# A change to a kernel

A Trainium2 kernel in raw Bass. Each change is traced through the code before it is run; then its result is given, and at the end why.

## The inputs

From the reference program:

~~~python
D_MODEL = 1024
BATCH = 1
SEQ = 512
DEPTH = 1
PLE_DIM = 256
HEAD_DIM = 64
D_CONF = 3 * D_MODEL // 8
D_SHORT = 3 * D_MODEL // 8
D_POOL = D_MODEL - D_CONF - D_SHORT
D_IN = 2 * D_CONF + 3 * D_SHORT + D_POOL
IN_SPLITS = tuple(int(v) for v in np.cumsum([D_CONF, D_CONF, D_SHORT, D_SHORT, D_SHORT]))
CONF_KERNEL = 31
SHORT_KERNEL = 3
POOL_WINDOWS = (2, 4, 8, 16)
N_POOL_GROUPS = len(POOL_WINDOWS)
POOL_GROUP = D_POOL // N_POOL_GROUPS
N_EXPERTS = 32
TOP_K = 4
D_EXPERT = D_MODEL
SWIGLU_LIMIT = 7.0
SWIGLU_ALPHA = 1.702
MOE_BLOCK = 128
LN_EPS = 1e-5
DEEPNORM_ALPHA = float((2 * DEPTH) ** 0.25)
DEEPNORM_BETA = float((8 * DEPTH) ** -0.25)
ATTN_WIDTH = D_MODEL // 2
ATTN_HEADS = 8
ATTN_HEAD_DIM = ATTN_WIDTH // ATTN_HEADS
DILATED_PAIRS = ((128, 1), (512, 4), (2048, 16))
ATTN_BLOCK = 128
ROPE_THETA = 10000.0
HGRN_WIDTH = D_MODEL - ATTN_WIDTH
HGRN_EXPAND = 128
HGRN_HEADS = HGRN_WIDTH // HGRN_EXPAND
HGRN_CHUNK = 16
NORM_EPS = 1e-6
def setup_inputs(seed=0):
    out = dict(first_inputs(seed))
    for name, value in second_inputs(seed + 1).items():
        if name != "x":
            out[name + "_2"] = value
    return out
def setup_inputs(seed=0):
    import zlib
    import numpy as np
    out = dict(_drawn_inputs(seed))
    spreads = {}
    factors = {'conv_a_b': 2.698,
     'ln_a_b': 3.908,
     'router_b': 2.71,
     'b_gate_up': 7.932,
     'b_down': 5.238,
     'norm1_w_2': 4.296,
     'hgrn_norm_w_2': 6.846,
     'norm2_w_2': 13.47,
     'final_norm_w_2': 7.444}
    for name, (base, spread) in spreads.items():
        noise = np.random.default_rng([zlib.crc32(name.encode()), seed]).standard_normal(out[name].shape)
        drawn = base * np.exp(spread * noise) if base else spread * noise
        out[name] = __import__('jax').numpy.asarray(drawn.astype(out[name].dtype))
    for name, factor in factors.items():
        out[name] = (out[name] * factor).astype(out[name].dtype)
    return out
~~~

## The kernel

This version passes the check below. Parts that the changes do not touch are left out, as marked.

~~~python
from contextlib import ExitStack
import numpy as np
import concourse.bass as bass
from concourse import mybir
ALU = mybir.AluOpType
ACT = mybir.ActivationFunctionType
AX = mybir.AxisListType
F32 = mybir.dt.float32
F32R = mybir.dt.float32r
I32 = mybir.dt.int32
U32 = mybir.dt.uint32
P = 128
S = 512
# ... lines 14 to 22 left out
E = 32
# ... lines 24 to 30 left out
CAP = 96
BLOCKS = (S * TOPK + E * (CAP - 1)) // CAP
TABLE = BLOCKS + 4
LEAST_BLOCKS = -(-S * TOPK // CAP)
MAX_PER_EXPERT = -(-S // CAP)
META = 64
NB_META = 57
META_T = META - 1
META_LAST = META - 2
CHUNKS = 2
ROUNDS = 3
GU_PIECES = 8
PIECES = 12
ORDER = [0, 1, 10, 11, 2, 3, 4, 5, 6, 7, 8, 9]
PLACE = [ORDER.index(i) for i in range(PIECES)]
# ... lines 46 to 66 left out
CH = 4096
# ... lines 68 to 83 left out
for _name, _n in (("conv_a_w", NC_T * CONV_A), ("conv_a_b", NC_T), ("ln_a_g", NC_T), ("ln_a_b", NC_T),
                  ("conv_b_w", NC_T * CONV_B), ("pool_scale", 2), ("ln1_g", KT), ("ln1_b", KT),
                  ("norm1", KT), ("norm2", KT), ("hg_norm", HG_HEADS), ("lb", 2 * HG_HEADS),
                  ("eps", 2), ("expert", 1)):
# ... lines 88 to 99 left out
    def wait(self, but=0):
        self.eng.wait_ge(self.sem, self.base + self.n - but)
def build(nc, a):
    ctx = ExitStack()
    with ctx:
# ... lines 105 to 109 left out
        with ExitStack() as alias:
            ring_r = [alias.enter_context(nc.sbuf_tensor(f"ring_r{n}", [P, w], F32R)) for n, w in enumerate(parts)]
# ... lines 112 to 124 left out
        meta = sb("meta", [1, META], I32)
# ... lines 126 to 131 left out
        def ring_at(at, n, of=None):
# ... lines 133 to 141 left out
        before = cst[:, 2 * P:3 * P]
        xT = v(0, KT * S).rearrange("p (k t) -> p k t", k=KT)
        x_hi = ring_at(5 * CH, KT * S, ring_r).rearrange("p (k t) -> p k t", k=KT)
        x_lo = ring_at(4 * CH, KT * S, ring_r).rearrange("p (k t) -> p k t", k=KT)
# ... lines 146 to 158 left out
        AV, AG, CG, BV, BG, PL = [0, 2, 4], [1, 3, 5], [6, 8, 10], [7, 9, 11], [14, 15, 16], [12, 13]
# ... lines 160 to 187 left out
        bias_row = v(4096, 4 * 512)[CAP:CAP + 1, :]
# ... lines 189 to 198 left out
        raw_w = [ring_at(n * HW, HW) for n in range(PIECES)]
        w_lo = [ring_at(n * HW, HW, ring_r) for n in range(PIECES)]
# ... lines 201 to 252 left out
        on = c2[:, 2 * S:6 * S].rearrange("p (j c) -> p j c", j=TT)
# ... lines 254 to 277 left out
        names = """xT_in consts_in xtok_in start_in ln_rows_in late_in table_zeroed h_out scattered y_out z_ready z_evac
# ... lines 279 to 282 left out
            idx_kept tok_kept rows_in bias_in bias_spread seeded hi_done lo_done used gate_done
            sig_done act_ready xt_ready x_hi x_lo turned act_hi act_lo y_copied row_sel_ready sums_ready c2_in s2_ready x2_ready ss_ready
            un_ready unT_ready uT_done_a uT_done_v p_ready p_evac hsig_ready rot_done fK_ready lv_ready lv_upd
            lv_copied asum_ready p_evac_v vt_ready vt_evac o_ready o_evac ostd_ready on_ready oT_ready
            hmix_ready sc_ready sc_done e2_ready pn_ready pt_ready pt_evac pv_ready pv_evac o2_ready h3_ready
            u2T_hi u2T_lo f_ready fs_ready f_evac fhi_done flo_done kt_hi kt_lo fd_ready
            out_ready out_written pool_waited dve_steps pool_steps moe_dve lb_ready
             q_ready""".split()
        s = {n: sem(n) for n in names}
        chunk_in = [sem(f"chunk_in{n}") for n in range(RING)]
        raw_in = [sem(f"raw_in{n}") for n in range(PIECES)]
        sum_in = [sem(f"sum_in{n}") for n in range(TT)]
        swap_in = [sem(f"swap_in{n}") for n in range(2)]
        pre_used = {3: ("z_ready", 4), 4: ("z_ready", 8), 5: ("z_ready", 8), 6: ("z_ready", 12), 7: ("z_ready", 17),
                    8: ("z_ready", 17), 9: ("mix_ready", 2 * TT)}
        post_used = [("p_ready", 2 * (h + 1)) for h in range(10)] + [("vt_ready", 4)]
        assert len(post_used) == HALVES - RING2
        def chunk_cols(n):
            return {4: KT * P, 9: 2 * D}.get(n, CH)
        def chunk(eng, n):
            q = PRE_SLOT[n]
            eng.wait_ge(chunk_in[q], 16 * PRE_SLOT[0:n + 1].count(q))
            return slot(q)
        def after(b, s):
            return b * PIECES + (s + 1)
        def landed(eng, b, s):
            i = ORDER[s]
            eng.wait_ge(raw_in[i], b * 16 if i >= 10 else b * 16 + 16)
        def pair(first, s):
            return {1: 2, 4: 3, 5: 1}.get(s, s % PAIRS) if first else s % PAIRS
        def counted(edge, s):
            return 3 if edge and s in (1, 2) else 1
        def at_cols(h, q, t, n):
            if t == q * P:
                at = (h * TT + q) * P
            else:
                at = HG_HEADS * S + h * (AT_HEAD - S) + AT_ROW[q] - q * P + t - (q + 1) * P
            return AT[:, at:at + n]
        def half_in(eng, h):
            q = h % RING2
            eng.wait_ge(chunk_in[q], 16 * (PRE_SLOT.count(q) + h // RING2 + 1))
        def out_rows(eng, n):
            q = 2 - n
            eng.wait_ge(chunk_in[q], 16 * (PRE_SLOT.count(q) + len(range(q, HALVES, RING2)) + 1))
            return slot(q).rearrange("p (k c) -> p k c", k=KT)
        def bdn_bank(g):
            return bank[3] if g == 6 else bank[5 * (g % 2)]
        def xt_bank(b, q):
            return bank[6 + q] if isinstance(b, int) and b == 0 else bank[4 + q]
        def ffn_used(f):
            return 2 * f + 2 if f < FFN_T else 2 * FFN_T + (f - FFN_T) + 1
        block = ctx.enter_context(nc.Block())
        @block.sync
        def _(sp):
            x_rows = a["xT"].rearrange("p (k t) -> p k t", k=KT)
            sp.dma_start(xT[:, 0:2, :], x_rows[:, 0:2, :]).then_inc(s["start_in"], 16)
            sp.dma_start(slot(0)[:, 0:CH // 4], a["wd"][0, :, 0:CH // 4]).then_inc(s["start_in"], 16)
            sp.dma_start(xT[:, 2:KT, :], x_rows[:, 2:KT, :]).then_inc(s["xT_in"], 16)
            sp.dma_start(slot(0)[:, CH // 4:CH // 2], a["wd"][0, :, CH // 4:CH // 2]).then_inc(s["xT_in"], 16)
            sp.dma_start(slot(0)[:, CH // 2:CH], a["wd"][0, :, CH // 2:CH]).then_inc(chunk_in[0], 16)
            for n in range(1, PRE):
                if n == 2:
                    sp.wait_ge(s["consts_in"], 16 * 9)
                if n in pre_used:
                    sp.wait_ge(s[pre_used[n][0]], pre_used[n][1])
                sp.dma_start(slot(PRE_SLOT[n])[:, 0:chunk_cols(n)], a["wd"][n, :, 0:chunk_cols(n)])\
                  .then_inc(chunk_in[PRE_SLOT[n]], 16)
            sp.wait_ge(s["meta_ready"], 3)
            T = sp.value_load(meta[0:1, META_T:META_T + 1], min_val=LEAST_BLOCKS, max_val=BLOCKS)
# ... lines 352 to 360 stand in the diff
                    elif i == 6:
                        sp.wait_ge(s["plep_ready"], 2 * TT)
                    elif i == 7:
                        sp.wait_ge(s["bdn_ready"], 2 * TT)
                    elif i == 8:
# ... lines 366 to 371 stand in the diff
            sp.dma_start(rowvec[:, D:2 * D], a["rows"][3:4, :].broadcast_to([P, D])).then_inc(s["ln_rows_in"], 16)
            def more_loads(b):
                with sp.If(b[0] < T):
                    block_loads(b[0], False)
                    if b[1:]:
                        more_loads(b[1:])
            with sp.Fori(1, BLOCKS, ROUNDS) as b:
                more_loads([b + q for q in range(ROUNDS)])
            for n in range(HALVES):
                if n < RING2:
                    sp.wait_ge(s["used"], last * PIECES + (PLACE[2 * n + 1] + 1))
                else:
                    sp.wait_ge(s[post_used[n - RING2][0]], post_used[n - RING2][1])
                sp.dma_start(p_raw[n % RING2], a["wp"][n]).then_inc(chunk_in[n % RING2], 16)
                if n == 1:
                    sp.wait_ge(s["y_out"], last * 16)
                    for i in range(TT):
                        sp.dma_start(acc[:, i, :], sum_dram[i * P:(i + 1) * P, :]).then_inc(sum_in[i], 16)
                if n == 2:
                    sp.wait_ge(s["used"], last * PIECES + (PLACE[7] + 1))
                    sp.dma_start(token_row[0:CAP, :], a["tokens"].broadcast_to([CAP, S])).then_inc(s["late_in"], 16)
                    sp.dma_start(c2[:, S:4 * S], a["c2"]).then_inc(s["c2_in"], 16)
                    sp.dma_start(lmask, a["lmask"].rearrange("p (l s) -> p l s", l=8)).then_inc(s["c2_in"], 16)
            for n in range(2):
                sp.wait_ge(s["vt_ready"], 4 + 4 * n)
                sp.dma_start(slot(2 - n), a["wo"][n]).then_inc(chunk_in[2 - n], 16)
            for f in range(FFN_HALVES):
                if f == 0:
                    sp.wait_ge(s["vt_ready"], 8)
                elif f == 2:
                    sp.wait_ge(s["sc_done"], HEADS * TT)
                    sp.wait_ge(s["oT_ready"], TT)
                elif f >= FRAW:
                    sp.wait_ge(s["flo_done"], HALVES + WO_PARTS + f - FRAW + 1)
                sp.dma_start(fraw_w[f % FRAW], a["wf"][f]).then_inc(chunk_in[3 + f % FRAW], 16)
                if f == 2 * FRAW:
                    sp.wait_ge(s["o2_ready"], 2 * TT)
                    sp.dma_start(rowvec[:, 0:D], a["rows"][4:5, :].broadcast_to([P, D])).then_inc(s["ln_rows_in"], 16)
            for i in range(TT - 1):
                sp.wait_ge(s["out_ready"], i + 1)
                sp.dma_start(a["out"][i * P:(i + 1) * P, :], outt[:, i, :]).then_inc(s["out_written"], 16)
            for n in range(2):
                part = slice(n * 512, (n + 1) * 512)
                sp.wait_ge(s["out_ready"], TT + n)
                sp.dma_start(a["out"][(TT - 1) * P:TT * P, part], outt[:, TT - 1, part]).then_inc(s["out_written"], 16)
            sp.wait_ge(s["out_written"], 16 * (TT + 1))
        @block.gpsimd
        def _(pool):
            step = Steps(pool, s["pool_steps"])
            places_row = places[0:CAP, :, :].rearrange("p n o -> p (n o)")
            step.mark(pool.memset(upad[:, :, 0:CONV_A - 1], 0.0))
            step.mark(pool.memset(cpad[:, :, 0:CONV_B - 1], 0.0))
            step.mark(pool.memset(ppad[:, :, 0:POOL_PAD], 0.0))
            pool.memset(pwin[:, :, 0:POOL_PAD], 0.0).then_inc(s["pads_ready"], 1)
            pool.dma_start(slot_dram.rearrange("(p n) o -> p (n o)", p=CAP).bitcast(I32), a["table0"]).then_inc(s["table_zeroed"], 16)
            pool.wait_ge(s["ln_rows_in"], 32)
            for i in range(TT):
                pool.wait_ge(s["hn_ready"], TT)
                pool.tensor_tensor(acc[:, i, :], hn[:, i, :], rowvec[:, 0:D], ALU.mult).then_inc(s["h_ready"], 1)
                pool.wait_ge(s["h_ready"], 2 * i + 1)
                pool.tensor_tensor(acc[:, i, :], acc[:, i, :], rowvec[:, D:2 * D], ALU.add).then_inc(s["h_ready"], 1)
                pool.wait_ge(s["h_ready"], 2 * i + 2)
                pool.dma_start(h_dram[i * P:(i + 1) * P, :], acc[:, i, :]).then_inc(s["h_out"], 16)
            pool.wait_ge(s["table_zeroed"], 16)
            pool.wait_ge(s["dest_ready"], 1)
            for i in range(TT):
                for k in range(TOPK):
                    c = i * TOPK + k
                    pool.indirect_dma_start(slot_dram, bass.IndirectOffsetOnAxis(ap=dest[:, c:c + 1], axis=0),
                                            pairs[:, 4 * c:4 * c + 4], None).then_inc(s["scattered"], 16)
            pool.wait_ge(s["scattered"], 16 * TT * TOPK)
            pool.dma_start(places_row, slot_dram.rearrange("(p n) o -> p (n o)", p=CAP)).then_inc(s["idx_in"], 16)
            pool.wait_ge(s["idx_in"], 16)
            pool.wait_ge(s["h_out"], 16 * TT)
            pool.wait_ge(s["meta_ready"], 3)
            T = pool.value_load(meta[0:1, META_T:META_T + 1], min_val=LEAST_BLOCKS, max_val=BLOCKS)
            def wait_counted(name, value):
                pool.wait_ge(s[name], value)
                pool.sem_inc(s["pool_waited"], 1)
            def gather(b):
                pool.tensor_copy(idx_tok[0:CAP, :], places[0:CAP, bass.ds(b, 1), 1]).then_inc(s["tok_kept"], 1)
                wait_counted("tok_kept", b + 1)
# ... lines 454 to 460 stand in the diff
                pool.partition_broadcast(bias_wide, bias_row).then_inc(s["bias_spread"], 1)
            def keep_rows(b):
                pool.tensor_copy(idx_row[0:CAP, :], places[0:CAP, bass.ds(b, 1), 0]).then_inc(s["idx_kept"], 1)
                pool.tensor_copy(gate_cur[0:CAP, :], places[0:CAP, bass.ds(b, 1), 2].bitcast(F32)).then_inc(s["idx_kept"], 1)
            def rows_out(b):
                wait_counted("y_copied", b * 2 + 2)
                wait_counted("idx_kept", b * 2 + 2)
                pool.indirect_dma_start(sum_dram, bass.IndirectOffsetOnAxis(ap=idx_row[0:CAP, :], axis=0),
                                        y_sb[0:CAP, :], None, bounds_check=S + CAP - 1, compute_op=ALU.add)\
# ... lines 470 to 481 stand in the diff
            for i in range(TT):
                if i == TT - 1:
                    pool.wait_ge(s["pleg_ready"], 2 * TT)
                    step(pool.memset(spare_cols.bitcast(F32), 0.0))
                if i == 0:
                    wait_counted("rows_in", 16)
                    spread_bias(0, True)
                pool.wait_ge(s["bdn_done"], 2 * i + 2)
                pool.dma_start(sum_dram[i * P:(i + 1) * P, :], acc[:, i, :]).then_inc(s["sum_begun"], 16)
            block_pool(0, True)
            pool.wait_ge(s["sum_begun"], 16 * TT)
            def more_pool(b):
                with pool.If(b[0] < T):
                    block_pool(b[0], False)
                    if b[1:]:
                        more_pool(b[1:])
            with pool.Fori(1, BLOCKS, ROUNDS) as b:
                more_pool([b + q for q in range(ROUNDS)])
            def head_queries(h):
                lo = (h % 2) * DH
                other = DH - lo
                if h < 2:
                    pool.wait_ge(s["rot_done"], 1 if h == 0 else 8)
                    step(pool.memset(q_only[h][other:other + DH, :], 0.0))
                else:
                    pool.wait_ge(s["sc_ready"], TT * (h - 1))
                pool.tensor_copy(q_only[h % 2][lo:lo + DH, :], qkT[lo:lo + DH, h // 2, :]).then_inc(s["q_ready"], 1)
            for h in range(HEADS):
                head_queries(h)
        @block.scalar
        def _(act):
            act.wait_ge(s["start_in"], 32)
            act.dma_start(par[:, :], a["par"]).then_inc(s["consts_in"], 16)
            act.dma_start(cst[:, :], a["cst"]).then_inc(s["consts_in"], 16)
            act.dma_start(invcnt, a["invcnt"].rearrange("p (i t) -> p i t", i=2)).then_inc(s["consts_in"], 16)
            act.dma_start(poolw[:, :, :], a["poolw"].rearrange("p (i t) -> p i t", i=2)).then_inc(s["consts_in"], 16)
            act.dma_start(rw[:, :, :], a["rw"].rearrange("p (k e) -> p k e", k=KT)).then_inc(s["consts_in"], 16)
            act.dma_start(rb[:, :], a["rb"].broadcast_to([P, E])).then_inc(s["consts_in"], 16)
            act.dma_start(eiota[:, :], a["eiota"].broadcast_to([P, E])).then_inc(s["consts_in"], 16)
            act.dma_start(pairs[:, :].bitcast(I32), a["pairs"]).then_inc(s["consts_in"], 16)
            act.dma_start(blockid[:, :], a["blockid"].broadcast_to([P, META])).then_inc(s["consts_in"], 16)
            def z_hi(c):
                chunk(act, c)
                act.activation(zw_hi[c], zw_raw[c], ACT.Copy).then_inc(s["zhi_done"], 1)
            act.wait_ge(s["xT_in"], 32)
            act.activation(x_hi[:, 0:KT // 2, :], xT[:, 0:KT // 2, :], ACT.Copy).then_inc(s["zhi_done"], 1)
            act.activation(x_hi[:, KT // 2:KT, :], xT[:, KT // 2:KT, :], ACT.Copy).then_inc(s["zhi_done"], 1)
            z_hi(1)
            for j in range(17):
                dst = ppad[:, j - PL[0], POOL_PAD:PP] if j in PL else z[:, j, :]
                if j == PL[0]:
                    act.wait_ge(s["pads_ready"], 1)
                act.wait_ge(s["z_ready"], j + 1)
                act.activation(dst, bank[j % 4][:, :], ACT.Sigmoid if j in AG else ACT.Copy).then_inc(s["z_evac"], 1)
                if j in (1, 5, 9):
                    z_hi(2 + (j - 1) // 4)
            act.dma_start(hn, a["xtok"].rearrange("p (i d) -> p i d", i=TT)).then_inc(s["xtok_in"], 16)
            for r in range(2):
                act.dma_start(rowvec[:, r * D:(r + 1) * D], a["rows"][r:r + 1, :].broadcast_to([P, D]))\
                   .then_inc(s["ln_rows_in"], 16)
            for rows in WO_ROWS:
                for n in range(2):
                    chunk(act, 5 + n)
                    act.activation(wo_hi[n][:, rows], wo_raw[n][:, rows], ACT.Copy).then_inc(s["zhi_done"], 1)
            def mix_hi(k):
                act.activation(mixT_hi[k], mixT[k], ACT.Copy).then_inc(s["zhi_done"], 1)
# ... lines 548 to 575 left out
            act.wait_ge(s["router_ready"], 1)
            act.activation(lgT[0:E, :], bank[0][0:E, :], ACT.Copy).then_inc(s["lgT_ready"], 1)
            act.wait_ge(s["e_ready"], 1)
            act.activation(gate[:, :, :], gate[:, :, :], ACT.Exp).then_inc(s["e_ready"], 1)
            def split_hi(b, s_, first=False, end=None):
                landed(act, b, s_)
                if end is not None:
                    act.wait_ge(s["used"], after(end, PIECES + s_ - 4))
                elif not first or s_ >= 8:
                    act.wait_ge(s["used"], after(b, s_ - 4))
                elif s_ == 1:
                    act.wait_ge(s["plep_ready"], 2 * TT)
                    act.wait_ge(s["ple_evac"], 6)
                elif s_ == 4:
                    act.wait_ge(s["bdn_ready"], 2 * TT)
                elif s_ == 5:
                    act.wait_ge(s["ple_evac"], 2 * TT)
                elif s_ == 6:
                    act.wait_ge(s["used"], after(0, 1))
                elif s_ == 7:
                    act.wait_ge(s["used"], after(0, 4))
                act.activation(w_hi[pair(first, s_)], raw_w[ORDER[s_]], ACT.Copy)\
                   .then_inc(s["hi_done"], counted(first or end is not None, s_))
            def ple_gate(g):
                act.wait_ge(s["pleg_ready"], g + 1)
                if g >= 4:
                    act.wait_ge(s["ple_evac"], g - 3)
                act.activation(sgate[g % 4], bank[1 + g % 2][:, :], ACT.Sigmoid)
                act.wait_ge(s["plep_ready"], g + 1)
                act.activation(pproj[g % 4], bank[3 + g % 2][:, :], ACT.Copy).then_inc(s["ple_parts"], 1)
            act.wait_ge(s["h_ready"], 2 * TT)
            act.wait_ge(s["hnT_ready"], KT)
            def gathered_hi(b):
                act.wait_ge(s["xt_ready"], b + 1)
                for q in range(2):
                    ins = act.activation(xT_hi[:, 4 * q:4 * q + 4, 0:CAP],
                                         xt_bank(b, q)[:, 0:4 * CAP].rearrange("p (k s) -> p k s", k=4), ACT.Copy)
                ins.then_inc(s["x_hi"], 1)
            for g in range(2 * TT):
                if g == 2 * TT - 1:
                    act.wait_ge(s["pleg_ready"], 2 * TT)
                    gathered_hi(0)
                ple_gate(g)
                if g == 2 * TT - 2:
                    split_hi(0, 0, True)
                if g == 2:
                    act.wait_ge(s["gT_ready"], 1)
                    act.activation(GT, bank[6][:, :], ACT.Copy).then_inc(s["GT_ready"], 1)
                if g == 0:
                    act.wait_ge(s["late_in"], 32)
                    act.activation(bdn_parts, bdn, ACT.Copy).then_inc(s["bdn_parts"], 1)
            act.wait_ge(s["meta_ready"], 3)
            T = act.value_load(meta[0:1, META_T:META_T + 1], min_val=LEAST_BLOCKS, max_val=BLOCKS)
            last = act.value_load(meta[0:1, META_LAST:META_LAST + 1], min_val=LEAST_BLOCKS - 1, max_val=BLOCKS - 1)
            def sigmoids(b, c):
                act.wait_ge(s["gate_done"], b * CHUNKS + (c + 1))
                act.activation(sig_sb[0:CAP, :], bank[2 * c][0:CAP, :], ACT.Sigmoid, scale=SW_ALPHA)\
                   .then_inc(s["sig_done"], 1)
            def turned_hi(b, c):
                act.wait_ge(s["turned"], b * CHUNKS + (c + 1))
                act.activation(actT_hi[:, 4 * c:4 * c + 4, 0:CAP],
                               bank[4 + c][:, 0:4 * CAP].rearrange("p (k s) -> p k s", k=4), ACT.Copy)\
                   .then_inc(s["act_hi"], 1)
            def seeds(b, c, first=False):
                if c == 0:
                    act.wait_ge(s["bias_spread"], b + 1)
# ... lines 642 to 648 stand in the diff
                    act.wait_ge(s["act_ready"], b * CHUNKS)
                for h in range(2):
                    q = 2 * c + h
                    ins = act.activation(bank[q][:, :], bias_wide[:, q * 512:(q + 1) * 512], ACT.Identity if h else ACT.Copy,
                                         **(dict(bias=ones[:, 0:1]) if h else {}))
                ins.then_inc(s["seeded"], 1)
            def outputs(b):
                act.wait_ge(s["used"], after(b + 1, 3))
                act.wait_ge(s["idx_kept"], b * 2 + 2)
                for n in range(2):
                    act.activation(y_sb[0:CAP, n * 512:(n + 1) * 512], bank[6 + n][0:CAP, :], ACT.Copy,
                                   scale=gate_cur[0:CAP, :]).then_inc(s["y_copied"], 1)
            def first_chunk(b, first=False):
                sigmoids(b, 0)
                split_hi(b, 9, first)
                split_hi(b, 10, first)
                turned_hi(b, 0)
                split_hi(b, 11, first)
            seeds(0, 0, True)
            for s_ in (1, 4, 5):
                split_hi(0, s_, True)
            seeds(0, 1, True)
            for s_ in range(6, 9):
                split_hi(0, s_, True)
            first_chunk(0, True)
            def half_hi(h):
                half_in(act, h)
                act.activation(p_hi[h % RING2], p_raw[h % RING2], ACT.Copy).then_inc(s["fhi_done"], 1)
            def block_act(b):
# ... lines 678 to 685 stand in the diff
                seeds(b, 1)
                for s_ in range(4, 8):
                    split_hi(b, s_)
                outputs(b - 1)
                split_hi(b, 8)
                first_chunk(b)
            def rest_act(b):
                sigmoids(last, 1)
                split_hi(b, 2, end=last)
                turned_hi(last, 1)
                split_hi(b, 3, end=last)
                half_hi(0)
                half_hi(1)
                outputs(last)
            def more_act(b):
                with act.If(b[0] < T):
                    block_act(b[0])
                    if b[1:]:
                        more_act(b[1:])
            with act.Fori(1, BLOCKS + 1, ROUNDS) as b:
                with act.If(b <= T):
                    more_act([b + q for q in range(ROUNDS)])
                    with act.If(T < b + ROUNDS):
                        rest_act(T)
            def deviation(i):
                act.wait_ge(s["v1_ready"], TT + i + 1)
                act.activation(rstd[:, i:i + 1], mva[:, i, 1:2], ACT.Sqrt, bias=eps_ln).then_inc(s["s2_ready"], 1)
            def mean_square(i):
                act.wait_ge(s["x2_ready"], X2_SECOND[i])
                act.activation(un[:, i, :], h2[:, i, :], ACT.Square, accum_out=rstd[:, 4 + i:5 + i]).then_inc(s["ss_ready"], 1)
                act.wait_ge(s["ss_ready"], 2 * i + 1)
                act.activation(rstd[:, 4 + i:5 + i], rstd[:, 4 + i:5 + i], ACT.Sqrt, bias=eps_rms, scale=1.0 / D)\
                   .then_inc(s["ss_ready"], 1)
            def normed(i):
                act.wait_ge(s["x2_ready"], X2_ROOT[i])
                act.activation(un[:, i, :], h2[:, i, :], ACT.Copy, scale=rstd[:, 4 + i:5 + i]).then_inc(s["un_ready"], 1)
            deviation(0)
            mean_square(0)
            deviation(1)
            normed(0)
            mean_square(1)
            deviation(2)
            normed(1)
            deviation(3)
            mean_square(2)
            mean_square(3)
            for k in range(KT):
                act.wait_ge(s["unT_ready"], k + 1)
                act.activation(uT_hi[:, k, :], bank[k][:, :], ACT.Copy, scale=pcol("norm1", k)).then_inc(s["uT_done_a"], 1)
            half_hi(2)
            act.wait_ge(s["lb_ready"], 1)
            act.activation(small[:, 0:2 * HG_HEADS], small[:, 0:2 * HG_HEADS], ACT.Exp).then_inc(s["lb_ready"], 1)
            for j in range(20):
                act.wait_ge(s["p_ready"], j + 1)
                if j < 4:
                    act.activation(hQ[:, j * S:(j + 1) * S], bank[j % 2][:, :], ACT.Sigmoid).then_inc(s["hsig_ready"], 1)
                elif j < 8:
                    act.activation(hF[:, (j - 4) * S:(j - 3) * S], bank[j % 2][:, :], ACT.Sigmoid).then_inc(s["hsig_ready"], 1)
                elif j < 12:
                    act.activation(hG[:, j - 8, :], bank[j % 2][:, :], ACT.Sigmoid).then_inc(s["hsig_ready"], 1)
                else:
                    m = j - 12
                    if m >= 2:
                        act.wait_ge(s["rot_done"], m - 1)
                    act.activation(raw[:, m % 2, :], bank[j % 2][:, :], ACT.Copy).then_inc(s["p_evac"], 1)
                    act.wait_ge(s["p_evac"], m + 1)
# ... lines 752 to 883 left out
        def _(pe):
# ... lines 885 to 889 left out
            def product(out, x_hi, x_lo, w_hi, w_lo, start, stop):
                pe.matmul(out, x_hi, w_hi, start=start, stop=False, skip_group_check=True)
                pe.matmul(out, x_hi, w_lo, start=False, stop=False, skip_group_check=True)
                return pe.matmul(out, x_lo, w_hi, start=False, stop=stop, skip_group_check=True)
# ... lines 894 to 908 left out
            def z_tile(j):
# ... lines 910 to 914 left out
                for k in range(KT):
                    ins = product(bank[j % 4][:, :], hi[:, k, at:at + P], lo[:, k, at:at + P], x_hi[:, k, :], x_lo[:, k, :],
# ... lines 917 to 1014 left out
            def gathered(b):
                pe.wait_ge(s["rows_in"], b * 16 + 16)
# ... lines 1017 to 1045 left out
            T = pe.value_load(meta[0:1, META_T:META_T + 1], min_val=LEAST_BLOCKS, max_val=BLOCKS)
            last = pe.value_load(meta[0:1, META_LAST:META_LAST + 1], min_val=LEAST_BLOCKS - 1, max_val=BLOCKS - 1)
            pe.wait_ge(s["ple_parts"], 2 * TT - 1)
            def turn(b, c):
                pe.wait_ge(s["act_ready"], b * CHUNKS + (c + 1))
# ... lines 1051 to 1079 left out
            def rest_of_down(b, last=False):
                pe.wait_ge(s["act_lo"], b * CHUNKS)
                down(b, 2, last)
                down(b, 3)
            def block_pe(b, first):
                pe.wait_ge(s["x_lo"], b + 1)
                if first:
                    pe.wait_ge(s["pool_steps"], 4)
                pe.wait_ge(s["seeded"], b * CHUNKS + 1)
# ... lines 1089 to 1099 left out
                pe.wait_ge(s["seeded"], b * CHUNKS + 2)
# ... lines 1101 to 1105 left out
                pe.wait_ge(s["act_lo"], b * CHUNKS + 1)
# ... lines 1107 to 1131 left out
            def more_pe(b):
                with pe.If(b[0] < T):
# ... lines 1134 to 1136 left out
            with pe.Fori(1, BLOCKS + 1, ROUNDS) as b:
                with pe.If(b <= T):
                    more_pe([b + q for q in range(ROUNDS)])
                    with pe.If(T < b + ROUNDS):
                        sum_begun(0)
                        turn(last, 1)
                        rest_of_down(T, True)
                        token_sums(T)
# ... lines 1145 to 1357 left out
        def _(dve):
# ... lines 1359 to 1362 left out
            for q in range(2):
                half = slice(q * KT // 2, (q + 1) * KT // 2)
                dve.wait_ge(s["zhi_done"], q + 1)
                dve.tensor_tensor(x_lo[:, half, :], xT[:, half, :], x_hi[:, half, :].bitcast(F32), ALU.subtract)\
# ... lines 1367 to 1523 left out
            dve.tensor_copy(meta[0:1, 0:NB_META], metaf[0:1, 0:NB_META]).then_inc(s["meta_ready"], 1)
            step(dve.tensor_scalar(metaf[0:1, META_LAST:META_LAST + 1], end[0:1, E - 1:E], -1.0, None, ALU.add))
            dve.tensor_copy(meta[0:1, META_LAST:META_LAST + 1], metaf[0:1, META_LAST:META_LAST + 1])\
               .then_inc(s["meta_ready"], 1)
            dve.tensor_copy(meta[0:1, META_T:META], end[0:1, E - 1:E]).then_inc(s["meta_ready"], 1)
# ... lines 1529 to 1541 left out
            def gathered_lo(b):
# ... lines 1543 to 1547 left out
                ins.then_inc(s["x_lo"], 1)
# ... lines 1549 to 1571 left out
            T = dve.value_load(meta[0:1, META_T:META_T + 1], min_val=LEAST_BLOCKS, max_val=BLOCKS)
            last = dve.value_load(meta[0:1, META_LAST:META_LAST + 1], min_val=LEAST_BLOCKS - 1, max_val=BLOCKS - 1)
            def turned_lo(b, c):
                dve.wait_ge(s["act_hi"], b * CHUNKS + (c + 1))
# ... lines 1576 to 1579 left out
            def activations(b, c):
                own = Steps(dve, s["moe_dve"], b * (2 * CHUNKS) + 2 * c)
# ... lines 1582 to 1584 left out
                dve.wait_ge(s["sig_done"], b * CHUNKS + (c + 1))
                own(dve.tensor_tensor(sig, bank[2 * c][0:CAP, :], sig, ALU.mult))
                dve.scalar_tensor_tensor(act_sb[c][0:CAP, :], sig, TOP_GATE, up, ALU.min, ALU.mult)\
                   .then_inc(s["act_ready"], 1)
# ... lines 1589 to 1613 left out
            def more_dve(b):
                with dve.If(b[0] < T):
# ... lines 1616 to 1618 left out
            with dve.Fori(1, BLOCKS + 1, ROUNDS) as b:
                with dve.If(b <= T):
                    more_dve([b + q for q in range(ROUNDS)])
                    with dve.If(T < b + ROUNDS):
                        rest_dve(T)
# ... lines 1624 to 1627 left out
                step.wait()
                dve.bn_aggr(mva[:, i, :], stats[:, :, :].rearrange("p a b -> p (a b)")).then_inc(s["v1_ready"], 1)
                if i == 0:
                    dve.wait_ge(s["ln_rows_in"], 64)
                dve.wait_ge(s["v1_ready"], TT + i + 1)
                for q in range(2):
                    part = slice(q * 512, (q + 1) * 512)
                    ins = dve.scalar_tensor_tensor(acc[:, i, part], bank[2 * i + q][:, :], mva[:, i, 0:1], rowvec[:, part],
                                                   ALU.subtract, ALU.mult)
                ins.then_inc(s["x2_ready"], 1)
            def second_norm(i):
                dve.wait_ge(s["s2_ready"], i + 1)
                step(dve.reciprocal(rstd[:, i:i + 1], rstd[:, i:i + 1]))
                dve.wait_ge(s["x2_ready"], X2_FIRST[i])
                dve.scalar_tensor_tensor(h2[:, i, :], acc[:, i, :], rstd[:, i:i + 1], rowvec[:, D:2 * D], ALU.mult, ALU.add)\
                   .then_inc(s["x2_ready"], 1)
            def first_root(i):
                dve.wait_ge(s["ss_ready"], 2 * i + 2)
                return dve.reciprocal(rstd[:, 4 + i:5 + i], rstd[:, 4 + i:5 + i])
            def first_rms(i):
                step(first_root(i))
                dve.wait_ge(s["un_ready"], i)
                dve.tensor_scalar(un[:, i, :], h2[:, i, :], rstd[:, 4 + i:5 + i], None, ALU.mult).then_inc(s["un_ready"], 1)
            def half_lo(h):
                dve.wait_ge(s["fhi_done"], h + 1)
                dve.tensor_tensor(p_lo[h % RING2], p_raw[h % RING2], p_hi[h % RING2].bitcast(F32), ALU.subtract)\
                   .then_inc(s["flo_done"], 1)
            half_lo(0)
            dve.wait_ge(s["late_in"], 48)
            dve.wait_ge(s["idx_kept"], T * 2)
            step(dve.tensor_copy(token_of[0:CAP, :], idx_row[0:CAP, :]))
            dve.tensor_scalar(token_sel[0:CAP, :], token_row[0:CAP, :], token_of[0:CAP, :], None, ALU.is_equal)\
               .then_inc(s["row_sel_ready"], 1)
            half_lo(1)
            combine(0)
            second_norm(0)
            combine(1)
            first_root(0).then_inc(s["x2_ready"], 1)
            second_norm(1)
            combine(2)
            first_root(1).then_inc(s["x2_ready"], 1)
            combine(3)
            second_norm(2)
            second_norm(3)
            first_rms(2)
            first_rms(3)
            for k in range(KT):
                dve.wait_ge(s["uT_done_a"], k + 1)
                dve.scalar_tensor_tensor(uT_lo[k], bank[k][:, :], pcol("norm1", k), uT_hi[:, k, :].bitcast(F32),
                                         ALU.mult, ALU.subtract).then_inc(s["uT_done_v"], 1)
            half_lo(2)
            H4 = HG_HEADS
            l0, l1 = par[:, PAR["lb"]:PAR["lb"] + H4], par[:, PAR["lb"] + H4:PAR["lb"] + 2 * H4]
            e0, e1, top, lb, lb1 = (small[:, n * H4:(n + 1) * H4] for n in range(5))
            step(dve.tensor_tensor(top, l0, l1, ALU.max))
            step(dve.tensor_tensor(e0, l0, top, ALU.subtract))
            dve.tensor_tensor(e1, l1, top, ALU.subtract).then_inc(s["lb_ready"], 1)
            dve.wait_ge(s["lb_ready"], 2)
            step(dve.tensor_tensor(top, e0, e1, ALU.add))
            step(dve.reciprocal(top, top))
            step(dve.tensor_tensor(lb, e0, top, ALU.mult))
            step(dve.tensor_tensor(lb1, e1, top, ALU.mult))
            for j in range(4):
                part = hQ[:, j * S:(j + 1) * S]
                dve.wait_ge(s["hsig_ready"], j + 1)
                dve.tensor_tensor(part, part, bank[j % 2][:, :], ALU.mult).then_inc(s["p_evac_v"], 1)
# ... lines 1694 to 1699 stand in the diff
                step(dve.tensor_scalar(part, part, lb1[:, j:j + 1], lb[:, j:j + 1], ALU.mult, ALU.add))
                ins = dve.tensor_scalar(hK[:, j * S:(j + 1) * S], part, -1.0, 1.0, ALU.mult, ALU.add)
                if j == 3:
                    ins.then_inc(s["fK_ready"], 1)
                if j % 2 == 0:
                    half_lo(4 + j // 2)
            def rotate(m):
                dve.wait_ge(s["p_evac"], m + 1)
                if m == 0:
                    dve.wait_ge(s["c2_in"], 32)
                step.mark(dve.tensor_tensor(qkT[:, m, :], raw[:, m % 2, :], cosT, ALU.mult))
                dve.wait_ge(swap_in[m % 2], 64 * (m // 2 + 1))
                step(dve.tensor_tensor(swp[:, m % 2, :], swp[:, m % 2, :], sinT, ALU.mult))
                dve.tensor_tensor(qkT[:, m, :], qkT[:, m, :], swp[:, m % 2, :], ALU.add).then_inc(s["rot_done"], 1)
            for n in range(LEVELS + 1):
                dve.wait_ge(s["lv_ready"], n + 1)
                if n == 0:
                    dve.wait_ge(s["fK_ready"], 1)
                    dve.tensor_tensor(hQ, hQ, hF, ALU.mult).then_inc(s["lv_upd"], 1)
                    dve.wait_ge(s["c2_in"], 32)
                elif n < LEVELS:
                    L = 1 << (n - 1)
                    qv = hQ.rearrange("p (n a l) -> p n a l", a=2, l=L)
                    kv = hK.rearrange("p (n a l) -> p n a l", a=2, l=L)
                    tv = tot[n - 1].rearrange("p (n a) -> p n a", a=2)
                    N = HG_HEADS * S // (2 * L)
                    dve.wait_ge(s["lv_upd"], n)
                    step.mark(dve.tensor_tensor(tot[n], tv[:, :, 0], tv[:, :, 1], ALU.mult))
                    step.mark(dve.tensor_tensor(qv[:, :, 1, :], qv[:, :, 1, :],
                                                tv[:, :, 0:1].broadcast_to([P, N, L]), ALU.mult))
                    dve.tensor_tensor(kv[:, :, 0, :], kv[:, :, 0, :], tv[:, :, 1:2].broadcast_to([P, N, L]), ALU.mult)\
                       .then_inc(s["lv_upd"], 1)
                    step.wait()
                for h in range(HG_HEADS):
                    src = bank[2 + h]
                    if n <= TILE_LEVELS:
                        ins = dve.copy_predicated(AT[:, h * S:(h + 1) * S].rearrange("p (j t) -> p j t", j=TT),
                                                  lmask[:, n, :].unsqueeze(1).broadcast_to([P, TT, P]),
                                                  src[:, :].rearrange("p (j t) -> p j t", j=TT))
                    elif n == TILE_LEVELS + 1:
                        for j in range(2):
                            ins = dve.tensor_copy(at_cols(h, 2 * j, (2 * j + 1) * P, P),
                                                  src[:, j * P:(j + 1) * P])
                    else:
                        for j in range(2):
                            ins = dve.tensor_copy(at_cols(h, j, 2 * P, 2 * P), src[:, 2 * j * P:2 * (j + 1) * P])
                ins.then_inc(s["lv_copied"], 1)
                if n < 4:
                    dve.wait_ge(s["hsig_ready"], 9 + n)
                    dve.scalar_tensor_tensor(hG[:, n, :], bank[n % 2][:, :], pcol("hg_norm", n), hG[:, n, :],
                                             ALU.mult, ALU.mult).then_inc(s["p_evac_v"], 1)
                if n >= 5:
                    rotate(n - 5)
                if n % 2:
                    half_lo(6 + n // 2)
            half_lo(11)
            for m in range(5, 8):
                rotate(m)
            def masked(u):
                i = u % TT
                w = (i + 1) * P
                dve.wait_ge(s["sc_ready"], u + 1)
                dve.tensor_tensor_reduce(sc[i], bank[u % 2][:, 0:w], madd[:, S - w:S], -SCALE, -NEG * 4,
                                         ALU.add, ALU.min, att_s[:, i:i + 1]).then_inc(s["sc_done"], 1)
            def weighted(u):
                i = u % TT
# ... lines 1766 to 1874 left out
def constants():
# ... lines 1876 to 1881 left out
    c["invcnt"] = (1.0 / np.minimum(t[None, None, :] + 1, windows.T[:, :, None])).astype(f).reshape(P, 2 * S)
# ... lines 1883 to 1889 left out
    c["expert"] = np.where(p < 2 * E, p % E, -1).astype(f)[:, None]
# ... lines 1891 to 1906 left out
def kernel(**inputs):
# ... lines 1908 to 1931 left out
    gu = x["w_gate_up"][0].reshape(E, 4, 2, P, 2, CHUNKS, 512)
# ... lines 1933 to 1945 left out
    arrays["par"] = np.concatenate(
        [per_channel(x["conv_a_w"][0]), per_channel(x["conv_a_b"]), per_channel(x["ln_a_g"]), per_channel(x["ln_a_b"]),
# ... lines 1948 to 1950 left out
         np.tile(np.array([[LN_EPS, NORM_EPS]], np.float32), (P, 1)), c.pop("expert")], axis=1)
# ... lines 1952 to 1962 left out
    bgu = np.zeros((P, 4 * 512), np.float32)
    bgu[0:E] = bgu[E:2 * E] = x["b_gate_up"][0].reshape(E, 2, CHUNKS, 512).transpose(0, 2, 1, 3).reshape(E, -1)
    arrays["bgu"] = bgu
# ... lines 1966 to 1976 left out
~~~

## The check

Each version is built for the chip and then run in the instruction-level simulator with its race detector on. The run must end, and the outputs must be finite and agree with the reference within bounds. A version can fail by a data race, a semaphore race, a deadlock, NaN or inf, wrong values, a read of memory that it has not written, or a refusal by the build. The simulator fills memory that was never written with NaN and refuses most reads of bytes that still belong to an earlier tile.

## Change 1, to the kernel above

~~~diff
--- before.py
+++ after.py
@@ -352,9 +352,8 @@
             last = sp.value_load(meta[0:1, META_LAST:META_LAST + 1], min_val=LEAST_BLOCKS - 1, max_val=BLOCKS - 1)
             def block_loads(b, first):
                 expert = sp.value_load(meta[0:1, bass.ts(b, 1)], min_val=0, max_val=E - 1)
-                if not first:
-                    sp.wait_ge(s["bias_spread"], b)
-                sp.dma_start(bias_row, a["bgu"][bass.ts(expert, 1), :]).then_inc(s["bias_in"], 16)
+                if first:
+                    sp.dma_start(bias_row, a["bgu"][bass.ts(expert, 1), :]).then_inc(s["bias_in"], 16)
                 for i in range(PIECES):
                     if not first:
                         sp.wait_ge(s["used"], after(b, PLACE[i]) if i >= 10 else after(b - 1, PLACE[i]))
@@ -366,6 +365,9 @@
                         sp.wait_ge(s["pleg_ready"], 2 * TT)
                     sp.dma_start(raw_w[i], a["wmoe"][bass.ts(expert, 1), i].rearrange("o p n -> (o p) n"))\
                       .then_inc(raw_in[i], 16)
+                following = sp.value_load(meta[0:1, bass.ds(b + 1, 1)], min_val=0, max_val=E - 1)
+                sp.wait_ge(s["bias_spread"], b + 1)
+                sp.dma_start(bias_row, a["bgu"][bass.ts(following, 1), :]).then_inc(s["bias_in"], 16)
             block_loads(0, True)
             sp.wait_ge(s["h_ready"], 2 * TT)
             sp.dma_start(rowvec[:, 0:D], a["rows"][2:3, :].broadcast_to([P, D])).then_inc(s["ln_rows_in"], 16)
@@ -454,7 +456,7 @@
                 pool.indirect_dma_start(xg[0:CAP, :], None, h_dram,
                                         bass.IndirectOffsetOnAxis(ap=idx_tok[0:CAP, :], axis=0))\
                     .then_inc(s["rows_in"], 16)
-            def spread_bias(b, first):
+            def spread_bias(b, first=False):
                 wait_counted("bias_in", b * 16 + 16)
                 if not first:
                     wait_counted("seeded", b * CHUNKS)
@@ -470,12 +472,12 @@
                     .then_inc(s["y_out"], 16)
             def block_pool(b, first):
                 wait_counted("rows_in", b * 16 + 16)
-                if not first:
-                    spread_bias(b, first)
                 wait_counted("xt_ready", b + 1)
                 gather(b + 1)
                 if not first:
                     rows_out(b - 1)
+                spread_bias(b + 1)
+                if not first:
                     wait_counted("y_out", b * 16)
                 keep_rows(b)
             gather(0)
@@ -642,7 +644,7 @@
                     if first:
                         act.wait_ge(s["bdn_done"], 5)
                     else:
-                        act.wait_ge(s["x_lo"], b + 1)
+                        act.wait_ge(s["act_ready"], b * CHUNKS - 1)
                 elif first:
                     act.wait_ge(s["bdn_done"], 7)
                 else:
@@ -678,8 +680,8 @@
                 split_hi(b, 0)
                 sigmoids(b - 1, 1)
                 gathered_hi(b)
+                seeds(b, 0)
                 split_hi(b, 1)
-                seeds(b, 0)
                 split_hi(b, 2)
                 turned_hi(b - 1, 1)
                 split_hi(b, 3)
@@ -1694,6 +1696,7 @@
                 if j == 2:
                     half_lo(3)
             step.mark(dve.memset(AT, 0.0))
+            dve.wait_ge(s["bias_spread"], T + 1)
             for j in range(4):
                 part = hF[:, j * S:(j + 1) * S]
                 dve.wait_ge(s["hsig_ready"], 5 + j)
~~~

### Trace

1. Diff in order, without judgement.
- SP `block_loads`: `bias_row` is loaded at the head only when `first`. A tail is added: a load of `meta[b+1]`, a wait `bias_spread >= b+1`, and a DMA of bgu row `following` into `bias_row` (+16 on `bias_in`).
- Pool `spread_bias`: `first` gets a default.
- Pool `block_pool`: `spread_bias(b)` leaves. `spread_bias(b + 1)` follows `rows_out(b-1)`, for block 0 too.
- ScalarE `seeds(b, 0)`: `x_lo >= b+1` becomes `act_ready >= 2b-1`, guarding banks 0 and 1.
- ScalarE `block_act`: `seeds(b, 0)` moves ahead of `split_hi(b, 1)`.
- VectorE: a wait `bias_spread >= T+1` is added before the `hF`/`hK` loop.

2. Semaphore counts, first trips. The head DMA brings `bias_in` to 16. Pool runs `spread_bias(0, True)` in the `sum_begun` loop at `i == 0`: it waits `bias_in >= 16`, then makes `bias_spread` 1. The tail of `block_loads(0)` waits for 1 and issues the next row, so `bias_in` reaches 32. `block_pool(0, True)` runs `spread_bias(1)`: waits 32 and `seeded >= 2`. `seeds(0,0,True)` and `seeds(0,1,True)` give 2. `bias_spread` becomes 2, and `seeds(1,0)` wants 2. The numbers meet.

3. Middle and last trips. At b=20, SP waits 21, which `block_pool(19)` gives. It then issues the load that makes `bias_in` 352. `block_pool(20)` calls `spread_bias(21)`, waiting for 21*16+16 = 352 and `seeded >= 42`, the end of `seeds(20,1)`. At b=T-1, SP issues load number T+1, and Pool waits for 16T+16 and `seeded >= 2T`. `bias_spread` ends at T+1, exactly what VectorE now asks for. Each bias load has been preceded by a wait for the previous spread, so only one load is in flight on `bias_in` and no partial count of two DMAs can mix.

4. Can the new SP tail deadlock? In `block_loads(b)` pieces 10 and 11 wait `used >= after(b, 2)` and `after(b, 3)`, that is 12b+3 and 12b+4, so the tail comes only once TensorE is into block b. TensorE there needs `seeded >= 2b+1`, hence `bias_spread >= b+1`, made in `block_pool(b-1)` from the load in the tail of `block_loads(b-1)`. That tail needs `used` 12(b-1)+4, a block earlier. The chain always goes back one block and ends at the head load. It is acyclic on the printed waits.

5. Can Pool's new order deadlock? `spread_bias(b+1)` needs `seeded >= 2b+2` from `seeds(b,1)`. In `block_act(b)` that stands before `outputs(b-1)`, and `rows_out(b-1)` already waited for that output. `keep_rows(b)` now follows the spread. `outputs(b)` needs `idx_kept >= 2b+2` only in `block_act(b+1)` or `rest_act`. For the last block, `rest_act` needs `idx_kept >= 2T`; Pool needs the T+1 load, and SP needs `used` 12(T-1)+4, already reachable in block T-1. No cycle.

6. Are banks 0 and 1 free at the earlier seed? `seeds(b,0)` writes `bank[0]` and `bank[1]`. The previous block's chunk 0 is read by `sigmoids(b-1,0)` in `bank[0]`, and by `activations(b-1,0)`, whose last instruction raises `act_ready` to 2(b-1)+1 = 2b-1. That last instruction reads `up`, so `up` is computed before it. `turned_hi` uses banks 4 and 5, `xt_bank` 4 and 5 for later blocks, outputs 6 and 7. The PSUM rule of the Trainium skill, no two engines on one bank and quadrant at once, is met by the 2b-1 wait. The seeds do not touch `xt_bank`; TensorE still waits `x_lo >= b+1`.

7. `bias_wide` reuse. `spread_bias(b+1)` rewrites it after `seeded >= 2b+2`, when all four reads of block b are done. `seeds(b+1,0)` reads after `bias_spread >= b+2`. Closed both ways. `bias_row` is rewritten only after the spread that reads it has completed.

8. Is the new DMA's index good at b=T-1? BLOCKS = (2048+3040)//96 = 53, so b+1 is at most 53, inside `NB_META` = 57 written columns; the copy into `meta` bears `meta_ready`, and SP waited for 3. What `metaf[T]` holds is in left-out lines. If it is a plain count of ended experts it would be 32, above `max_val=E - 1`. `bgu` has P = 128 rows, so row 32 lies in the array, and the spread for T is never seeded, so no result depends on it. Whether the value is clamped is unprinted; this stays a risk.

9. After the loop: the extra load and spread are live later than before. `bias_row` sits at partition 96 of `v(4096, 2048)`. The added VectorE wait precedes the first write of `hK` and orders it after the spread. ScalarE writes `hF` before that, having passed `idx_kept >= 2T`, incremented by a Pool instruction behind the spread. The Trainium skill warns that consecutive Pool instructions are no barrier between cores. Which of `c2`, `hF`, `hQ` or `AT` shares those bytes is in left-out lines. SP's `c2` load waits `used`, not `bias_spread >= T+1`. No printed overlap exists to follow.

10. `pool_waited` count. Later blocks: eight counted waits before and after. Block 0 goes from three to five. No printed line waits on that semaphore, so the changed total harms nothing visible.

11. Weighing. Counts, banks and dependency chain all hold in the printed lines. The riskiest new access is the unused T-th spread, with its reuse after the loop; it is closed for `hK` by `dve.wait_ge(s["bias_spread"], T + 1)`. Remaining doubts are an alias reached without that wait (a data race) and the value of `meta[T]`. The forecast is a pass with moderate confidence.

Verdict before the run: it passes the check (chance of passing: 64 in 100).

### Result

The version failed with a data race.

~~~text
RaceCondition: Serialization hazard (Pool instruction with Q7 core 6 reading SBUF partitions 96-111 then Pool instruction with Q7 core 0 reading SBUF partitions 96-111): the earlier instruction completes at semaphore $157 >= 32 and engine Pool has only waited for $157 >= 16 when the current instruction issues; two Q7 cores both reading, or both writing, the same 16 SBUF partitions at the same time can corrupt data and hang the Pool engine (seen on trn2 hardware). Make the Pool engine wait for the earlier instruction's completion before it issues the current one.
Earlier instruction:
I-858 :  PL DMACopy out=[dt.float32@room_set+4096:[[24576, 96], [1, 1024]]] in=[dt.float32@h_rows_set:[[1024, 512], [1, 1024]], dt.uint32@idx_tok_set:[[1, 96], [1, 1]], R[Pool_last_index_856]] queue=qPoolDynamic mode=Copy oob_is_err=True cce_op=AluOpType.bypass single_packet=False ant_dge_precooked=False  update:S[rows_in]+=16
Current instruction:
I-863 :  PL PartitionBroadcast out=[dt.float32@room_set+12288:[[24576, 128], [1, 2048]]] in=[dt.float32@room_set+2363392:[[24576, 1], [1, 2048]]] isa_opcode=240 verify=True op_name=PartitionBroadcast _channels=128  update:S[bias_spread]++1
~~~

## Trying a fix

The message pairs I-858, the gather of `gather(b + 1)`, with I-863, the broadcast of `spread_bias(b + 1)`. The gather completes at `rows_in >= 32`, yet Pool has waited only for 16, which fits `block_pool(0, True)`. The gather has core 6 reading partitions 96-111; the broadcast reads `bias_row` from partition 96 with core 0, the cores being counted from the operand's start. The moved line `spread_bias(b + 1)` put the spread behind the gather; before, it followed that block's `rows_in` wait. In later blocks `rows_out(b - 1)`, another indirect DMA, also stands unwaited in front, its `y_out` wait coming after. The repair needs `rows_in >= 16b+32` and `y_out >= 16b` before the spread. Waiting there keeps the early spread and its place ahead of `keep_rows(b)`.

~~~diff
--- before.py
+++ after.py
@@ -477,7 +477,7 @@
                 if not first:
                     rows_out(b - 1)
+                    wait_counted("y_out", b * 16)
+                wait_counted("rows_in", b * 16 + 32)
                 spread_bias(b + 1)
-                if not first:
-                    wait_counted("y_out", b * 16)
                 keep_rows(b)
             gather(0)
~~~

Both indirect DMAs are complete before the broadcast issues. Each added or moved wait is on work Pool has already issued, so neither should close a cycle. `pool_waited` rises once more per block, which matters only if a left-out line counts it. Hidden risks remain: the value of `meta[T]` against E - 1, the plain `sum_begun` DMAs still in flight in block 0, and a late reuse of the bytes of `bias_row`. A pass is more likely than not. Chance of passing: 71 in 100.

The patched version passed the check.

The pass confirms that waiting for `rows_in` and `y_out` before the broadcast removes the reported race and closes no cycle; the patched version was not run on a chip. It is a cure by completion waits. It gives up the overlap of the spread with the gather and with `rows_out(b - 1)`, while the spread stays a block early. No run tested the moved `y_out` wait alone, so its need rests on the rule.

## Why change 1 failed

The deciding rule is the check's: no two Q7 cores may both read, or both write, the same 16 partitions at once. The printed index operand covers only 96 partitions, so the gather's reach beyond them rests on the message. The waits between the two instructions do not cover the gather: `bias_in` counts SP's load and `seeded` counts block 0's seeds. Before the change, each spread followed a `rows_in` wait covering the newest gather. From block 2 on it also followed the preceding block's `y_out` wait, which covered the newest `rows_out`; before block 1's spread no `rows_out` had been issued. The hazard is real on trn2, so a chip is exposed too.

The trace in hindsight. Step 5 went wrong by omission. It took up "Pool's new order" only as a deadlock question and never asked what was still in flight on Pool when the broadcast issued. Writing `rows_in` beside the calls would have shown the gap, and `bias_row = v(4096, 4 * 512)[CAP:CAP + 1, :]` gives the start partition. Step 7 rightly closed `bias_row` and `bias_wide` as buffers, but nothing in the trace went on to ask which Q7 cores the broadcast uses. Step 9 cited the Trainium skill's warning that consecutive Pool instructions are no barrier between cores, but used it only after the loop. Step 11 named the T-th spread as riskiest, whereas the first moved spread, `spread_bias(1)` in `block_pool(0, True)`, failed.

The counts in steps 3, 4, 6 and 10 recount correctly. Step 8's doubt about `meta[T]` applies equally to the patched version, which keeps the same bounded load. Step 9's possible alias was not reported there either; that pass does not settle either point on a chip.

To carry over. When a Pool compute instruction is moved behind an indirect DMA issued from Pool, or behind another Pool compute instruction, compare the earlier one's completion value with the highest value Pool has waited for. If it is not covered, ask whether two different Q7 cores would both read, or both write, the same 16 partitions, even when the buffers are disjoint. For a compute instruction, count the cores from the operand's start partition.
